# Attention and state-space layer followed by gathered product-key experts

A Trainium2 kernel in raw Bass, and a series of changes to it. Each change is traced through the code, then its result is given.

`startup` makes the projections and the state-space branch; `trunk` then walks `NT` = 8 prompt tiles of 128 tokens and a ninth tile of 64 sample tokens. Each tile has numbered front slots `f` (attention, output, heads, combine), and `fronts` runs those below `lead(t)` during the expert steps of the tile before, if there is one. In an expert step Pool gathers one table row per token into a six-slot ring `UV`, DVE takes the dot product with `x1`, ACT applies Gelu and the gate and builds a scaled identity `D`, and PE accumulates `D` times the value half into banks 6 and 7, which `dve_sum` adds to `x1`. For the ninth tile SP copies `x1`, `icur` and `gcur` into partitions 64 to 127, so that one step serves two experts, and Pool waits for these copies on `spread`. Only semaphores order the engines.

## The kernel

This version passes the check below. Parts that the changes do not touch are left out, as marked.

~~~python
import math
from contextlib import ExitStack
import numpy as np
import concourse.bass as bass
from concourse import mybir
from concourse.alu_op_type import AluOpType as ALU
F32 = mybir.dt.float32
I32 = mybir.dt.int32
U32 = mybir.dt.uint32
ACT = mybir.ActivationFunctionType
X = mybir.AxisListType.X
P = 128
DM = 1024
KC = DM // P
SEQ = 1024
NT = SEQ // P
DB, DS = 8, 8
SR = DB * DS
TR = SEQ + SR
DA = 512
H = 4
DQ = 64
DV = 128
G, C, SP_ = 32, 16, 64
GP = G // 2
L = 8
NCH = SEQ // L
NC = NCH + DB
PAST = 1024
PG = 8
EH = 8
TOP = 16
NK = EH * TOP
NKEY = 128
EPS = 1e-5
ALPHA = 2.0 ** 0.25
LAM_INIT = 0.8 - 0.6 * math.exp(0.0)
SLOPE = [2.0 ** (-8.0 * (h + 1) / H) for h in range(H)]
QSCALE = [DQ ** -0.5 / s for s in SLOPE]
MASKED = -1e34
LOW = -3.0e38
WB = SEQ - P
RING = 6
# ... lines 44 to 46 left out
MAGIC = 12582912.0
class Steps:
    def __init__(self, eng, sem):
        self.eng, self.sem, self.n = eng, sem, 0
    def __call__(self, ins):
        self.n += 1
        ins.then_inc(self.sem, 1)
        self.eng.wait_ge(self.sem, self.n)
    def restart(self):
        self.eng.sem_clear(self.sem)
        self.n = 0
def build(nc, a, o):
    top = ExitStack()
    with top:
        def alloc(ctx):
            def sb(name, shape, dt=F32):
                return ctx.enter_context(nc.sbuf_tensor(name, shape, dt))
            return sb
        sems = {}
        def sem(name):
            if name not in sems:
                sems[name] = top.enter_context(nc.semaphore(name))
            return sems[name]
# ... lines 70 to 74 left out
        psum = top.enter_context(nc.psum_tensor("psum", [P, 8, 512], F32))
        bank = [psum[:, i, :] for i in range(8)]
        scr_q = nc.dram_tensor("scr_q", (P, H, TR), F32, kind="Internal").ap()
        scr_s = nc.dram_tensor("scr_s", (P, H, TR), F32, kind="Internal").ap()
        scr_u = nc.dram_tensor("scr_u", (G, C, L, NC), F32, kind="Internal").ap()
        scr_y = nc.dram_tensor("scr_y", (G, C, L, NC), F32, kind="Internal").ap()
        startup(nc, a, o, alloc, sem, ident, kT, vrows, neglam, bank, scr_q, scr_u, scr_y, scr_s)
        trunk(nc, a, o, alloc, sem, ident, kT, vrows, neglam, bank, psum, scr_q, scr_s)
def startup(nc, a, o, alloc, sem, ident, kT, vrows, neglam, bank, scr_q, scr_u, scr_y, scr_s):
    with ExitStack() as ctx:
# ... lines 85 to 100 left out
        BB = sb("BB", [P, 2, GP, C])
        bigA = sb("bigA", [P, G * P])
        bigB = sb("bigB", [P, 2 * GP * NC])
        CP = sb("CP", [P, 2, GP, L + 1, C])
        EX = sb("EX", [P, 2, GP, NCH])
# ... lines 106 to 108 left out
        BP = bigA[:, :].rearrange("p (n i j c) -> p n i j c", n=2, i=GP, j=L)
        T = bigA[:, :].rearrange("p (g c) -> p g c", g=G)
        W = bigB[:, 0:2 * GP * P].rearrange("p (i n c) -> p i n c", i=GP, n=2)
        HP = bigB[:, :].rearrange("p (n i c) -> p n i c", n=2, i=GP)
        K0 = tAB[0:C, :, :].rearrange("c a b -> c (a b)").rearrange("c (g m d) -> c g m d", g=G, m=L)
        V = kT[:, :, :].rearrange("p h t -> p (h t)").rearrange("p (n i c) -> p n i c", n=2, i=GP)
        U = vrows[:, :, :].rearrange("p t n -> p (t n)")[:, 0:G * NC].rearrange("p (g n) -> p g n", g=G)
# ... lines 116 to 125 left out
        CHUNK = [(0, 384), (384, 384), (768, TR - 768)]
        BLOCKS = [6, 7, 0, 1, 2, 3, 4, 5]
        U0, Q0, K_0, G0, V_0 = 0, 12, 24, 42, 62
        def rows_of(t):
            return P if t < NT else SR
        def glu_block(b):
            return (32 * b, 32) if b < 4 else (NCH, DB)
        def w_slot(i):
            return w[:, i % 3, :, :], f"w_in{i % 3}", 16 * (i // 3 + 1)
        with nc.Block() as block:
            @block.sync
            def _(sp):
                def w_load(i):
                    if i >= 3:
                        sp.wait_ge(sem("w_done"), i - 2)
                    sp.dma_start(w[:, i % 3, :, :], a["w_in"][BLOCKS[i]]).then_inc(sem(f"w_in{i % 3}"), 16)
                def x_load(c):
                    t0, n = CHUNK[c]
                    sp.dma_start(xT[:, :, t0:t0 + n], a["x_T"][:, :, t0:t0 + n]).then_inc(sem(f"xT_in{c}"), 16)
                def k_out(n):
                    blk, t = divmod(n, NT + 1)
                    rows = rows_of(t)
                    dst = k_rows[t * P:t * P + P, :] if t < NT else ks_rows
                    sp.wait_ge(sem("k_row"), n + 1)
                    sp.dma_start(dst[:, 256 * blk:256 * blk + 256], krow[:rows, n % 3, :]).then_inc(sem(f"k_out{n % 3}"), 16)
                def v_out(n):
                    blk, t = divmod(n, NT + 1)
                    rows = rows_of(t)
                    dst = v_rows[t * P:t * P + P, :] if t < NT else vs_rows
                    sp.wait_ge(sem("v_row"), n + 1)
                    sp.dma_start(dst[:, 256 * blk:256 * blk + 256], vrows[:rows, t, 256 * blk:256 * blk + 256])\
                      .then_inc(sem("v_out"), 16)
# ... lines 158 to 225 left out
            @block.gpsimd
            def _(pool):
                pool.memset(ident[:, :], 0.0).then_inc(sem("id0"), 1)
                pool.wait_ge(sem("id0"), 1)
                pool.affine_select(out=ident[:, :], in_=ident[:, :], compare_op=ALU.not_equal, fill=1.0,
                                   base=0, pattern=[[-1, P]], channel_multiplier=1).then_inc(sem("ident"), 1)
                pool.wait_ge(sem("ss_Wps"), 8)
                pool.memset(T, 0.0).then_inc(sem("T_zero"), 1)
            @block.tensor
            def _(pe):
                def ring(n):
                    if n >= 4:
                        pe.wait_ge(sem("z_ev"), n - 3)
                    return bank[n % 4]
                def columns(n, i, q, c):
                    slot, name, value = w_slot(i)
                    t0, cols = CHUNK[c]
                    pe.wait_ge(sem(name), value)
                    pe.wait_ge(sem(f"xT_in{c}"), 16)
                    out = ring(n)
                    for k in range(KC):
                        last = pe.matmul(out[:, 0:cols], slot[:, k, P * (q % 2):P * (q % 2) + P], xT[:, k, t0:t0 + cols],
                                         start=k == 0, stop=k == KC - 1)
                    last.then_inc(sem("z_ps"), 1)
                def rows(n, i, t):
                    slot, name, value = w_slot(i)
                    pe.wait_ge(sem(name), value)
                    r = rows_of(t)
                    out = ring(n)
                    for k in range(KC):
                        last = pe.matmul(out[:r, 0:256], xT[:, k, t * P:t * P + r], slot[:, k, :], start=k == 0, stop=k == KC - 1)
                    last.then_inc(sem("z_ps"), 1)
                def k_columns(n):
                    r = rows_of(n % (NT + 1))
                    pe.wait_ge(sem("k_row"), n + 1)
                    if n < 2:
                        pe.wait_ge(sem("ss_y"), GP // 3 + 1)
                    else:
                        pe.wait_ge(sem("k_Tcopied"), n - 1)
                    for c in range(2):
                        last = pe.transpose(bank[4 + n % 2][:, c * P:c * P + r], krow[:r, n % 3, c * P:(c + 1) * P], ident[:r, :r])
                    last.then_inc(sem("k_T"), 1)
                for n in range(12):
                    columns(U0 + n, n // 6, n // 3, n % 3)
                    if n % 6 == 5:
                        pe.sem_inc(sem("w_done"), 1)
                pe.wait_ge(sem("ident"), 1)
                pe.wait_ge(sem("ss_BP"), 1)
                for r in range(8):
# ... lines 275 to 353 left out
            def _(act):
# ... lines 355 to 366 left out
                act.activation(s1[:, 8, :], s1[:, 7, :], ACT.Sin)
                act.activation(s1[:, 9, :], s1[:, 7, :], ACT.Sin, scale=0.5).then_inc(sem("ss_sin"), 1)
                def evict(n, u, scale):
                    q, c = divmod(u % 12, 3)
                    cols = CHUNK[c][1]
# ... lines 372 to 377 left out
                    else:
                        ins = act.activation(st[:, u % 3, 0:cols], bank[n % 4][:, 0:cols], ACT.Copy, scale=scale)
                    ins.then_inc(sem("z_ev"), 1)
                    act.wait_ge(sem("z_ev"), n + 1)
                    act.sem_inc(sem("st_row"), 1)
# ... lines 383 to 389 left out
                for i in range(GP):
                    act.wait_ge(sem("ss_Vps"), i + 1)
                    act.activation(V[:, :, i, :], bank[4 + i % 2][:, 0:2 * NC].rearrange("p (n c) -> p n c", n=2),
                                   ACT.Copy).then_inc(sem("ss_Vcopied"), 1)
                for u in range(12, 24):
                    evict(Q0 + u - 12, u, QSCALE[(u - 12) // 3])
# ... lines 396 to 403 left out
                for n in range(2 * (NT + 1)):
                    r = rows_of(n % (NT + 1))
                    act.wait_ge(sem("z_ps"), K_0 + n + 1)
                    if n >= 3:
                        act.wait_ge(sem(f"k_out{n % 3}"), 16 * (n // 3))
                        act.wait_ge(sem("k_T"), n - 2)
                    act.activation(krow[:r, n % 3, :], bank[(K_0 + n) % 4][:r, 0:256], ACT.Copy).then_inc(sem("z_ev"), 1)
                    act.wait_ge(sem("z_ev"), K_0 + n + 1)
                    act.sem_inc(sem("k_row"), 1)
# ... lines 413 to 431 left out
            def _(dve):
# ... lines 433 to 587 left out
                u2 = B[:, 1, :, :].rearrange("p i c -> p (i c)")[:, 0:P].rearrange("p (b i) -> p b i", b=DB)
                for q, (x0, x1, op) in enumerate(((h0r, h0i, ALU.subtract), (h0i, h0r, ALU.add))):
                    tt(u1, x0, p8[0], ALU.mult)
                    step(tt(u2, x1, p8[1], ALU.mult))
                    step(tt(u1, u1, u2, op))
                    step(tt(tB[:, q * P:(q + 1) * P].rearrange("p (b i) -> p b i", b=DB), u1,
                            V[:, q, :, NCH:NC].rearrange("p i b -> p b i"), ALU.add))
                dve.sem_inc(sem("ss_hs"), 1)
                for n in range(2 * (NT + 1)):
                    blk, t = divmod(n, NT + 1)
                    r = rows_of(t)
                    dve.wait_ge(sem("k_T"), n + 1)
                    dve.tensor_copy(kT[:, 2 * blk:2 * blk + 2, t * P:t * P + r],
# ... lines 601 to 616 left out
def trunk(nc, a, o, alloc, sem, ident, kT, vrows, neglam, bank, psum, scr_q, scr_s):
    with ExitStack() as ctx:
        sb = alloc(ctx)
        w_out = sb("w_out_sb", [P, KC, DM])
        keysT = sb("keysT", [P, 2 * EH, NKEY])
        wq = sb("wq", [P, 2, KC, 2 * NKEY])
        lng = sb("lng", [P, 4, DM])
        subg = sb("subg", [P, DV])
        gk = sb("gk", [P, 2])
        bias = sb("bias", [P, SEQ + DS])
        qT = sb("qT", [P, H, P])
        oT = qT
        sT = sb("sT_t", [P, 4, P])
        E = sb("E", [P, 2 * SEQ])
        aT = sb("aT", [P, KC, P])
        x1 = sb("x1", [P, 2, DM])
        junk = sb("junk", [P, DM], mybir.dt.bfloat16)
        UV = sb("UV", [P, RING, 2 * DM])
        D = sb("D", [P, RING, P])
        id2 = sb("id2", [P, SR])
        small = sb("small", [P, 64])
        bn = sb("bn", [P, 2, 6])
        mv = sb("mv", [P, 2])
        bn2 = sb("bn2", [P, 2, 6])
        mv2 = sb("mv2", [P, 2])
        qh = sb("qh", [P, 2 * NKEY])
        qTh = sb("qTh", [P, 2, P])
        sc = sb("sc", [P, 2, 2 * NKEY])
        sc2 = sb("sc2", [P, 2 * NKEY])
        cand = sb("cand", [P, TOP * TOP])
        vt = sb("vt", [P, 2 * EH, TOP])
        it = sb("it", [P, 2 * EH, TOP], U32)
        itf = sb("itf", [P, 2 * EH, TOP])
        best = sb("best", [P, EH, TOP])
        pos = sb("pos", [P, EH, TOP], U32)
        pf = sb("pf", [P, NK])
        key = sb("key", [P, NK])
# ... lines 654 to 656 left out
        iot = sb("iot", [P, TOP])
        acts = sb("acts", [P, RING])
        ge = sb("ge", [P, RING])
        wge = sb("wge", [P, RING])
        qbd = sb("qbd", [P, H, 64])
        vnew = sc[0:DS, :, :].rearrange("p a b -> p (a b)")
# ... lines 663 to 671 left out
        def S2(c, nk):
            return psum[:, 2 * c:2 * c + 2, :].rearrange("p b n -> p (b n)")[:, 0:nk]
        y_prompt = o[0].rearrange("b t d -> (b t) d")
        y_sample = o[1].rearrange("b t d -> (b t) d")
# ... lines 676 to 678 left out
        def wait(eng, name, value):
            if value > 0:
                eng.wait_ge(sem(name), value)
        def steps(t):
            return NK if t < NT else NK // 2
        def rows_of(t):
            return P if t < NT else SR
        def number(t, k):
            return NK * t + k
        def order(t):
            return range(EH) if t < NT else (0, 4, 1, 5, 2, 6, 3, 7)
        def groups(t):
            return ((0, 1), (1, 3), (3, 8)) if t < NT else ((0, 2), (2, 4), (4, 8))
        def group_of(t, k):
            p = k // TOP if t < NT else 2 * (k // TOP)
            return next(g for g, (p0, p1) in enumerate(groups(t)) if p < p1)
        def column(t, k):
            return k if t < NT else 2 * (k - k % TOP) + k % TOP
        def landed(n):
            return f"uv_in{n % RING}", 16 * (n // RING + 1)
        def sp_pages(sp, b, kind, half):
            for pg in range(4 * half, 4 * half + 4):
                page = sp.value_load(pages[0:1, PG * b + pg:PG * b + pg + 1], min_val=0, max_val=ku.shape[0] - 1)
                src, dst, name = (ku, Kst[:, pg // 4, pg % 4, :], f"s_K{half}") if kind == "k" else \
                    (vu, vrows[:, pg, :], "s_V")
                sp.dma_start(dst, src[bass.ds(page, 1), :, :].rearrange("g t n -> (g t) n")).then_inc(sem(name), 16)
        def sp_front(sp, t):
            wait(sp, "h_ready", 2 * t)
            rows = rows_of(t)
            sp.dma_start(qT[:, :, :rows], scr_q[:, :, t * P:t * P + rows]).then_inc(sem("q_in"), 16)
            sp.dma_start(sT[:, :, :rows], scr_s[:, :, t * P:t * P + rows]).then_inc(sem("sT_in"), 16)
# ... lines 710 to 722 left out
                        for half in range(2):
                            wait(sp, "s_KTps", 8 * b + 4 * half + 4)
                            sp_pages(sp, b + 1, "k", half)
                wait(sp, "s_KTps", 8 * DB)
            wait(sp, "y_out3", 16 * (t - 1))
            sp.dma_start(x1[:, t % 2, :], a["x_all"][t * P:(t + 1) * P, :]).then_inc(sem("xin"), 16)
            if t == 0:
                sp.dma_start(w_out[:, :, :], a["w_out"][0].rearrange("(k p) n -> p k n", p=P)).then_inc(sem("w_out_in"), 16)
                for n, name in enumerate(("ln1_g", "ln1_b", "ln2_g", "ln2_b")):
                    sp.dma_start(lng[:, n, :], a[name][0, :].partition_broadcast(P)).then_inc(sem("ln_in"), 16)
            for e in range(EH):
                wait(sp, "q_ps", 8 * t + e - 1)
                sp.dma_start(wq[:, e % 2, :, :], a["peer_w_q"][order(t)[e]]).then_inc(sem(f"wq_in{e % 2}"), 16)
                if t == NT and e == EH - 2:
                    sp_spread(sp, 0)
        def sp_spread(sp, g):
            if g == 0:
                wait(sp, "x1_ready", NT + 1)
                sp.dma_start(x1[SR:P, NT % 2, :], x1[0:SR, NT % 2, :]).then_inc(sem("spread"), 16)
            p0, p1 = groups(NT)[g]
            wait(sp, "cur_ready", 3 * NT + g + 1)
            for cur in (icur, gcur):
                pairs = cur[:, NT % 2, TOP * p0:TOP * p1].rearrange("p (q s k) -> p s q k", s=2, k=TOP)
                sp.dma_start(pairs[SR:P, 0, :, :], pairs[0:SR, 1, :, :]).then_inc(sem("spread"), 16)
        def pool_gather(pool, t, k):
            n = number(t, k)
            g = group_of(t, k)
            wait(pool, "cur_ready", 3 * t + g + 1)
            if t == NT:
                wait(pool, "spread", 16 + 32 * (g + 1))
            wait(pool, "vsum_done", n - RING + 1)
            pool.indirect_dma_start(out=UV[:, n % RING, :], out_offset=None, in_=table,
                                    in_offset=bass.IndirectOffsetOnAxis(ap=icur[:, t % 2, column(t, k):column(t, k) + 1], axis=0))\
                .then_inc(sem(f"uv_in{n % RING}"), 16)
        def pe_scores(pe, t, h):
            wait(pe, "q_in", 16 * t + 16)
            if h == 0:
                wait(pe, "sc_ready", EH * t)
            wait(pe, "aT_ready", 4 * t + h)
            nk = P * (t + 1)
            for c in range(2):
                for k0 in range(0, nk, 512):
                    n = min(512, nk - k0)
                    last = pe.matmul(bank[2 * c + k0 // 512][:, 0:n], qT[64 * c:64 * c + 64, h, :],
                                     kT[64 * c:64 * c + 64, h, k0:k0 + n], start=True, stop=True)
            last.then_inc(sem("scores"), 1)
        def pe_map_columns(pe, t, h):
            wait(pe, "map_ready", 4 * t + h + 1)
            nk = P * (t + 1)
            for j in range(t + 1):
                last = pe.transpose(bank[j // 4][:, j % 4 * P:(j % 4 + 1) * P], Ef[:, nk + j * P:nk + (j + 1) * P], ident[:, :])
            last.then_inc(sem("aT_ps"), 1)
        def pe_values(pe, t, h):
            wait(pe, "aT_ready", 4 * t + h + 1)
            for j in range(t + 1):
                last = pe.matmul(bank[4][:, h * DV:(h + 1) * DV], aT[:, j, :], vrows[:, j, h * DV:(h + 1) * DV],
                                 start=j == 0, stop=j == t)
            last.then_inc(sem("o_ready"), 1)
        def pe_sample_keys(pe, b, r):
            for pg in (2 * r, 2 * r + 1):
                if pg % 4 == 0:
                    wait(pe, f"s_K{pg // 4}", 64 * (b + 1))
                wait(pe, "s_KT", 8 * b + pg - 1)
                for h in range(H):
                    last = pe.transpose(bank[(3, 5)[pg % 2]][:, h * P:(h + 1) * P],
                                        Kst[:, pg // 4, pg % 4, h * P:(h + 1) * P], ident[:, :])
                last.then_inc(sem("s_KTps"), 1)
        def pe_sample_scores(pe, b, half):
            if half == 0:
                wait(pe, "q_in", 16 * NT + 16)
                wait(pe, "s_KT", 8 * b + 8)
                wait(pe, "s_qbd", b + 1)
                wait(pe, "s_Om", b)
            for e, (k0, n) in list(enumerate(((0, 512), (512, 512), (SEQ + DS * b, DS))))[half:2 * half + 1]:
                for h in range(H):
                    last = pe.matmul(bank[e][0:64, 0:n], qbd[:, h, :], kT[:, h, k0:k0 + n], start=h == 0, stop=h == H - 1)
            if half:
                last.then_inc(sem("s_scores"), 1)
        def pe_sample_map(pe, b):
            wait(pe, "s_exp", b + 1)
            for pg in range(PG):
                pe.transpose(bank[0][:, 64 * pg:64 * pg + 64], Ef[0:64, P * pg:P * pg + P], ident[0:64, 0:64])
            pe.transpose(bank[1][0:DS, 0:64], Ef[0:64, SEQ:SEQ + DS], ident[0:64, 0:64]).then_inc(sem("s_PTps"), 1)
        def pe_sample_values(pe, b):
            wait(pe, "s_PT", b + 1)
            wait(pe, "s_V", 128 * (b + 1))
            wait(pe, "vnew_in", 16 * (b + 1))
            for pg in range(PG):
                pe.matmul(bank[2][0:64, :], aT[:, pg, 0:64], vrows[:, pg, :], start=pg == 0, stop=False)
            pe.matmul(bank[2][0:64, :], PTn[:, :], vnew, start=False, stop=True).then_inc(sem("s_O"), 1)
        def pe_sample_sum(pe, b):
            wait(pe, "s_Om", b + 1)
            pe.matmul(bank[4][0:64, :], sel[:, 56 - DS * b:120 - DS * b], Ef[0:64, SEQ + 16:SEQ + 16 + DA],
                      start=b == 0, stop=b == DB - 1).then_inc(sem("s_acc"), 1)
        def pe_output(pe, t, r):
# ... lines 818 to 833 left out
            if r == 13:
                wait(pe, "x1_ready", t + 1)
                for k in range(KC):
                    last = pe.transpose(bank[2 + k // 4][:, k % 4 * P:k % 4 * P + rows], x1[:rows, t % 2, k * P:(k + 1) * P],
                                        ident[:rows, :rows])
                last.then_inc(sem("x1T_ps"), 1)
        def pe_head(pe, t, e, r):
            n = EH * t + e
            rows = rows_of(t)
            if r == 0:
                if e == 0:
                    wait(pe, "x1T_ready", t + 1)
                wait(pe, f"wq_in{e % 2}", 64 * t + 16 * (e // 2) + 16)
                wait(pe, "q_copied", n)
                for k in range(KC):
                    last = pe.matmul(bank[4][:rows, 0:2 * NKEY], aT[:, k, :rows], wq[:, e % 2, k, :], start=k == 0, stop=k == KC - 1)
                last.then_inc(sem("q_ps"), 1)
            if r == 2:
                wait(pe, "q_copied", n + 1)
                for c in range(2):
                    last = pe.transpose(bank[5][:, c * P:c * P + rows], qh[:rows, c * NKEY:(c + 1) * NKEY], ident[:rows, :rows])
                last.then_inc(sem("qT_ps"), 1)
            if r == 4:
                wait(pe, "sc_ready", n)
                wait(pe, "qT_ready", n + 1)
                wait(pe, "keys_ready", 1)
                for c in range(2):
                    last = pe.matmul(bank[0][:rows, c * NKEY:(c + 1) * NKEY], qTh[:, c, :rows], keysT[:, 2 * order(t)[e] + c, :],
                                     start=True, stop=True)
                last.then_inc(sem("sc_ps"), 1)
        def pe_front(pe, t, f):
            if t < NT:
                h, r = divmod(f, AT)
                if h < H:
# ... lines 868 to 871 left out
                    if r == 10:
                        pe_values(pe, t, h)
            else:
                b, r = divmod(f, ST)
                if 1 <= b <= DB and r == 2:
                    pe_sample_values(pe, b - 1)
                if 1 <= b <= DB and r == 4:
                    pe_sample_sum(pe, b - 1)
                if b < DB:
                    if r < 4:
                        pe_sample_keys(pe, b, r)
                    if r in (4, 5):
                        pe_sample_scores(pe, b, r - 4)
                if 1 <= b <= DB and r == 1:
                    pe_sample_map(pe, b - 1)
            pe_output(pe, t, f - base(t))
            for e, r in heads_at(t, f):
                pe_head(pe, t, e, r)
        def pe_expert(pe, t, k):
            n = number(t, k)
            rows = rows_of(t)
            if k == 0:
                wait(pe, "sum_read", t)
            pe.wait_ge(sem(landed(n)[0]), landed(n)[1])
            wait(pe, "diag_done", n + 1)
            for e in range(2):
                ins = pe.matmul(bank[6 + e][:rows, :], D[:, n % RING, :rows], UV[:, n % RING, DM + 512 * e:DM + 512 * e + 512],
                                start=k == 0, stop=k == steps(t) - 1)
            ins.then_inc(sem("vsum_done"), 1)
        def act_attention(act, t, h, r):
            nk = P * (t + 1)
            if r == 4:
                wait(act, "max_ready", 4 * t + h + 1)
                for c in range(2):
                    last = act.activation(Ef[:, c * nk:(c + 1) * nk], Ef[:, c * nk:(c + 1) * nk], ACT.Exp,
                                          bias=small[:, 2 + c:3 + c], accum_out=small[:, 4 + c:5 + c])
                last.then_inc(sem("exp_ready"), 1)
            if r == 9:
                wait(act, "aT_ps", 4 * t + h + 1)
                for j in range(0, t + 1, 4):
                    n = min(4, t + 1 - j)
                    last = act.activation(aT[:, j:j + n, :].rearrange("p k t -> p (k t)"), bank[j // 4][:, 0:n * P], ACT.Copy)
                last.then_inc(sem("aT_ready"), 1)
        def act_sample(act, b, r):
            if b < DB and r < 4:
                for pg in (2 * r, 2 * r + 1):
# ... lines 918 to 920 left out
                    act.activation(kT[:, :, pg * P:(pg + 1) * P], bank[(3, 5)[pg % 2]][:, :].rearrange("p (h t) -> p h t", h=H),
                                   ACT.Copy).then_inc(sem("s_KT"), 1)
            if 1 <= b <= DB and r == 0:
                wait(act, "s_max", b)
                act.activation(Ef[0:64, 0:SEQ + DS], Ef[0:64, 0:SEQ + DS], ACT.Exp, bias=small[0:64, 2:3],
                               accum_out=small[0:64, 4:5]).then_inc(sem("s_exp"), 1)
            if 1 <= b <= DB and r == 1:
                wait(act, "s_PTps", b)
                act.activation(aT[:, :, 0:64], bank[0][:, :].rearrange("p (g r) -> p g r", g=PG), ACT.Copy)
                act.activation(PTn[:, :], bank[1][0:DS, 0:64], ACT.Copy).then_inc(sem("s_PT"), 1)
        def act_output(act, t, r):
            rows = rows_of(t)
            if r == 1:
                wait(act, "ss_ready", t + 1)
# ... lines 935 to 938 left out
            if r == 14:
                wait(act, "x1T_ps", t + 1)
                for e in range(2):
                    last = act.activation(aT[:, 4 * e:4 * e + 4, :rows],
                                          bank[2 + e][:, :].rearrange("p (k t) -> p k t", k=4)[:, :, :rows], ACT.Copy)
                last.then_inc(sem("x1T_ready"), 1)
        def act_head(act, t, e, r):
            n = EH * t + e
            rows = rows_of(t)
            if r == 1:
                wait(act, "q_ps", n + 1)
                act.activation(qh[:rows, :], bank[4][:rows, 0:2 * NKEY], ACT.Square, accum_out=small[:rows, 24 + e:25 + e])\
                   .then_inc(sem("q_sq"), 1)
                wait(act, "q_sq", n + 1)
                act.activation(qh[:rows, :], bank[4][:rows, 0:2 * NKEY], ACT.Copy).then_inc(sem("q_copied"), 1)
            if r == 3:
                wait(act, "qT_ps", n + 1)
                act.activation(qTh[:, :, :rows], bank[5][:, 0:2 * P].rearrange("p (c t) -> p c t", c=2)[:, :, :rows], ACT.Copy)\
                   .then_inc(sem("qT_ready"), 1)
            if r == 5:
                wait(act, "sc_ps", n + 1)
                wait(act, "topk_done", n - 1)
                act.activation(sc[:rows, e % 2, :], bank[0][:rows, 0:2 * NKEY], ACT.Copy).then_inc(sem("sc_ready"), 1)
        def act_combine(act, t, g, r):
            rows = rows_of(t)
            p0, p1 = groups(t)[g]
            if r == 1:
                wait(act, "qs_ready", 3 * t + g + 1)
                act.activation(small[:rows, 40 + p0:40 + p1], small[:rows, 32 + p0:32 + p1], ACT.Sqrt).then_inc(sem("qr_ready"), 1)
            if r == 3:
                wait(act, "lg_ready", 3 * t + g + 1)
                act.activation(gcur[:rows, t % 2, TOP * p0:TOP * p1].rearrange("p (e k) -> p e k", k=TOP), best[:rows, p0:p1, :],
                               ACT.Exp).then_inc(sem("ex_ready"), 1)
        def act_front(act, t, f):
            if t < NT:
                h, r = divmod(f, AT)
                if h < H:
                    act_attention(act, t, h, r)
            else:
                act_sample(act, *divmod(f, ST))
            act_output(act, t, f - base(t))
            for e, r in heads_at(t, f):
                act_head(act, t, e, r)
            for g in range(3):
                act_combine(act, t, g, f - combine_at(t, g))
        def act_expert(act, t, k):
            n = number(t, k)
            j = n % RING
            rows = rows_of(t)
            wait(act, "dot_done", n + 1)
            act.activation(ge[:, j:j + 1], acts[:, j:j + 1], ACT.Gelu).then_inc(sem("gelu_done"), 1)
            wait(act, "gelu_done", n + 1)
            act.activation(wge[:, j:j + 1], ge[:, j:j + 1], ACT.Copy, scale=gcur[:, t % 2, column(t, k):column(t, k) + 1])\
               .then_inc(sem("gated"), 1)
            wait(act, "gated", n + 1)
            act.activation(D[:, j, :rows], ident[:, :] if rows == P else id2[:, :], ACT.Copy, scale=wge[:, j:j + 1])\
               .then_inc(sem("diag_done"), 1)
        def act_finish(act, t, part):
            if part == 0:
                wait(act, "var2_ready", t + 1)
                rows = rows_of(t)
                act.activation(small[:rows, 19:20], small[:rows, 18:19], ACT.Sqrt).then_inc(sem("sd2_ready"), 1)
            if part == 1:
                wait(act, "y_ready", t + 1)
                dst = y_prompt[t * P:(t + 1) * P, :] if t < NT else y_sample
                act.dma_start(dst, x1[:rows_of(t), t % 2, :]).then_inc(sem("y_out3"), 16)
        def dve_attention(dve, step, t, h, r):
            nk = P * (t + 1)
            if r in (2, 3):
                c = r - 2
                wait(dve, "aT_ps", 4 * t + h)
                wait(dve, "scores", 4 * t + h + 1)
                step(dve.tensor_tensor_reduce(out=Ef[:, c * nk:(c + 1) * nk], in0=S2(c, nk), in1=bias[:, SEQ - nk:SEQ],
                                              scale=SLOPE[h], scalar=LOW, op0=ALU.add, op1=ALU.max,
                                              accum_out=small[:, c:c + 1]))
                if c:
# ... lines 1015 to 1023 left out
        def dve_sample_setup(dve, step):
            wait(dve, "aT_ps", 4 * NT)
            step(dve.tensor_scalar(bias[0:64, 0:WB], bias[0:64, 0:WB], rowc[:, 6:7], None, ALU.add))
            step(dve.tensor_scalar(bias[0:64, WB:SEQ], bias[0:64, WB - P:WB], float(P), None, ALU.add))
            step(dve.tensor_scalar(bias[0:64, SEQ:], iot[0:64, 0:DS], rowc[:, 0:1], None, ALU.subtract))
            step(dve.tensor_scalar(wm[:, 0:DS], bias[0:64, SEQ:], 0.0, MASKED, ALU.is_gt, ALU.mult))
            step(dve.tensor_tensor(bias[0:64, SEQ:], bias[0:64, SEQ:], wm[:, 0:DS], ALU.add))
        def dve_sample(dve, step, b, r):
# ... lines 1032 to 1040 left out
            if b < DB and r == 5:
                wait(dve, "s_acc", b)
                wait(dve, "s_scores", b + 1)
                S = psum[0:64, 0:3, :].rearrange("p b n -> p (b n)")[:, 0:SEQ + DS]
# ... lines 1045 to 1059 left out
        def layer_norm(dve, step, x, rows, gain, stats, agg, col, var_sem, sd_sem, n, part):
            if part == 0:
                for e in range(2):
                    ins = dve.bn_stats(stats[:rows, e, :], x[:rows, 512 * e:512 * e + 512])
                step(ins)
                step(dve.bn_aggr(agg[:rows, :], stats[:rows, :, :].rearrange("p a b -> p (a b)")))
                dve.tensor_scalar(small[:rows, col:col + 1], agg[:rows, 1:2], EPS, None, ALU.add).then_inc(sem(var_sem), 1)
            if part == 1:
                wait(dve, sd_sem, n)
                step(dve.reciprocal(small[:rows, col + 1:col + 2], small[:rows, col + 1:col + 2]))
                step(dve.tensor_scalar(x[:rows, :], x[:rows, :], agg[:rows, 0:1], small[:rows, col + 1:col + 2],
                                       ALU.subtract, ALU.mult))
                wait(dve, "ln_in", 64)
                step(dve.tensor_tensor(x[:rows, :], x[:rows, :], lng[:rows, gain, :], ALU.mult))
            if part == 2:
                return dve.tensor_tensor(x[:rows, :], x[:rows, :], lng[:rows, gain + 1, :], ALU.add)
        def dve_output(dve, step, t, r):
# ... lines 1077 to 1088 left out
            if r == 2:
                wait(dve, "sr_ready", t + 1)
                step(dve.reciprocal(small[:rows, 12:16], small[:rows, 12:16]))
                for h in range(H):
                    ins = dve.scalar_tensor_tensor(out=Ef[:rows, h * DV:(h + 1) * DV], in0=Ef[:rows, h * DV:(h + 1) * DV],
                                                   scalar=small[:rows, 12 + h:13 + h], in1=subg[:rows, :],
                                                   op0=ALU.mult, op1=ALU.mult)
                ins.then_inc(sem("on_ready"), 1)
            if r == 4:
                wait(dve, "oT_ps", t + 1)
# ... lines 1099 to 1107 left out
            if r in (10, 11, 12):
                ins = layer_norm(dve, step, x, rows, 0, bn, mv, 16, "var_ready", "sd_ready", t + 1, r - 10)
                if r == 12:
                    ins.then_inc(sem("x1_ready"), 1)
        def dve_topk(dve, step, src, scratch, vals, idxs):
            step(dve.max(vals[:, 0:8], src))
            step(dve.max_index(idxs[:, 0:8], vals[:, 0:8], src))
            step(dve.match_replace(scratch, vals[:, 0:8], src, LOW))
            step(dve.max(vals[:, 8:16], scratch))
            step(dve.max_index(idxs[:, 8:16], vals[:, 8:16], scratch))
# ... lines 1118 to 1133 left out
        def dve_combine(dve, step, t, g, r):
# ... lines 1135 to 1141 left out
            def wide(v):
                return v.rearrange("p (e u) -> p e u", u=1).broadcast_to((rows, ng, TOP))
            if r == 0:
                wait(dve, "q_copied", EH * t + p1)
# ... lines 1146 to 1148 left out
            if r == 2:
                wait(dve, "qr_ready", 3 * t + g + 1)
                step(dve.reciprocal(scale, scale))
                step(dve.tensor_copy(top, best[:rows, p0:p1, 0]))
                step(dve.tensor_tensor(best[:rows, p0:p1, :], best[:rows, p0:p1, :], wide(top), ALU.subtract))
                dve.tensor_tensor(best[:rows, p0:p1, :], best[:rows, p0:p1, :], wide(scale), ALU.mult)\
                   .then_inc(sem("lg_ready"), 1)
            for c, (op, n) in enumerate(((ALU.logical_shift_right, 4), (ALU.bitwise_and, 15))):
# ... lines 1157 to 1178 left out
        def dve_front(dve, step, t, f):
            if t < NT:
                h, r = divmod(f, AT)
                if h < H:
                    dve_attention(dve, step, t, h, r)
            else:
                if f == 0:
                    dve_sample_setup(dve, step)
                dve_sample(dve, step, *divmod(f, ST))
            dve_output(dve, step, t, f - base(t))
            for e, r in heads_at(t, f):
                dve_head(dve, step, t, e, r)
            for g in range(3):
                dve_combine(dve, step, t, g, f - combine_at(t, g))
        def dve_expert(dve, t, k):
            n = number(t, k)
            dve.wait_ge(sem(landed(n)[0]), landed(n)[1])
            wait(dve, "dot_done", n)
            dve.tensor_tensor_reduce(out=junk[:, :], in0=UV[:, n % RING, 0:DM], in1=x1[:, t % 2, :], scale=1.0,
                                     scalar=0.0, op0=ALU.mult, op1=ALU.add, accum_out=acts[:, n % RING:n % RING + 1])\
               .then_inc(sem("dot_done"), 1)
        def dve_sum(dve, step, t):
            rows = rows_of(t)
            x = x1[:rows, t % 2, :]
            wait(dve, "vsum_done", number(t, steps(t)))
            wait(dve, "dot_done", number(t, steps(t)))
            for e in range(2):
                ins = dve.scalar_tensor_tensor(out=x[:, 512 * e:512 * e + 512], in0=x[:, 512 * e:512 * e + 512],
                                               scalar=ALPHA, in1=bank[6 + e][:rows, :], op0=ALU.mult, op1=ALU.add)
            step(ins)
            dve.sem_inc(sem("sum_read"), 1)
        def dve_finish(dve, step, t, part):
            ins = layer_norm(dve, step, x1[:, t % 2, :], rows_of(t), 2, bn2, mv2, 18, "var2_ready", "sd2_ready", t + 1, part)
            if part == 2:
                ins.then_inc(sem("y_ready"), 1)
        AT = 12
        ST = 6
        def base(t):
            return 4 * AT if t < NT else ST * DB + 6
        def heads_from(t, e):
            return base(t) + 15 + (5 if t < NT else 4) * e
        def heads_at(t, f):
            return [(e, f - heads_from(t, e)) for e in range(EH) if 0 <= f - heads_from(t, e) < 10]
        def combine_at(t, g):
            return heads_from(t, groups(t)[g][1] - 1) + 10
        def lead(t):
            return combine_at(t, 0) + 5
        def fronts(t, k):
            own = [(t, lead(t) + k)]
            return own + [(t + 1, k - NK + lead(t + 1))] if t < NT and k >= NK - lead(t + 1) else own
        with nc.Block() as block:
            @block.sync
            def _(sp):
                sp.dma_start(pages[:, :], a["page_table"].rearrange("(o b) g -> o (b g)", o=1)).then_inc(sem("pages_in"), 16)
                sp.dma_start(keysT[:, :, :], a["peer_keys"]).then_inc(sem("keys_in"), 16)
                with nc.allow_non_contiguous_dma(reason="1 KB in all"):
                    sp.dma_start(gk[:, :], a["peer_q_g"][0].rearrange("(c d) -> d c", c=2)).then_inc(sem("keys_in"), 16)
                sp.dma_start(subg[:, :], a["attn_subln_g"][0, :].partition_broadcast(P)).then_inc(sem("keys_in"), 16)
                for t in range(NT + 1):
                    sp_front(sp, t)
                sp_spread(sp, 1)
                sp_spread(sp, 2)
                sp.wait_ge(sem("y_out3"), 16 * (NT + 1))
            @block.gpsimd
            def _(pool):
                pool.iota(Ef[:, 0:SEQ].bitcast(I32), [[1, SEQ]], base=P - SEQ, channel_multiplier=-1).then_inc(sem("iota"), 1)
                pool.iota(iot_i, [[1, TOP]], base=0, channel_multiplier=0).then_inc(sem("iota"), 1)
                pool.iota(rowi[:, :], [[0, 2]], base=0, channel_multiplier=1).then_inc(sem("iota"), 1)
                pool.memset(qbd[:, :, :], 0.0).then_inc(sem("iota"), 1)
                for t in range(NT + 1):
                    for k in range(steps(t)):
                        pool_gather(pool, t, k)
            @block.tensor
            def _(pe):
                for f in range(lead(0)):
                    pe_front(pe, 0, f)
                for t in range(NT + 1):
                    for k in range(steps(t)):
                        for u, f in fronts(t, k):
                            pe_front(pe, u, f)
                        pe_expert(pe, t, k)
            @block.scalar
            def _(act):
                for f in range(lead(0)):
                    act_front(act, 0, f)
                for t in range(NT + 1):
                    for k in range(steps(t)):
                        act_expert(act, t, k)
                        for u, f in fronts(t, k):
                            act_front(act, u, f)
                        if t and k in (4, 7):
                            act_finish(act, t - 1, (k - 4) // 3)
                act_finish(act, NT, 0)
                act_finish(act, NT, 1)
            @block.vector
            def _(dve):
# ... lines 1275 to 1280 left out
                step(dve.tensor_copy(iot[:, :], iot_i))
                step(dve.tensor_tensor(id2[:, :], ident[:, 0:SR], ident[:, SR:P], ALU.add))
                step(dve.tensor_scalar(subg[:, :], subg[:, :], 1.0 - LAM_INIT, None, ALU.mult))
                for c in range(2):
# ... lines 1285 to 1319 left out
_INS = ["x_all", "x_T", "cache_k", "cache_v", "page_table", "w_in", "lambdas", "attn_subln_g", "ssm_prm", "ssm_d",
        "ssm_w_glu", "ssm_b_glu", "w_out", "ln1_g", "ln1_b", "peer_w_q", "peer_q_g", "peer_keys", "peer_uv",
        "ln2_g", "ln2_b"]
_OUTS = [(1, SEQ, DM), (DB, DS, DM), (1, 1, SEQ, H, 2, DQ), (1, 1, SEQ, H, DV), (1, 1, G, SP_), (1, 1, G, SP_),
         (1, DB, DS, H, 2, DQ), (1, DB, DS, H, DV), (1, DB, G, SP_), (1, DB, G, SP_)]
def kernel(**inputs):
# ... lines 1326 to 1352 left out
    for n in _INS:
        arrays[f"in_{n}"] = data[n]
        ins[n] = nc.dram_tensor(f"in_{n}", data[n].shape, _mybir.dt.from_np(data[n].dtype), kind="ExternalInput").ap()
    outs = [nc.dram_tensor(f"out_{i}", shape, _mybir.dt.float32, kind="ExternalOutput").ap()
# ... lines 1357 to 1361 left out
~~~

## The check

Each version is built for the chip and then run in the instruction-level simulator with its race detector on. The run must end, and the outputs must be finite and agree with the reference within bounds. A version can fail by a data race (a PSUM bank conflict among them), a semaphore race, a deadlock, NaN or inf, wrong values, a read of memory that it has not written, or a refusal by the build. The simulator fills memory that was never written with NaN and refuses most reads of bytes that still belong to an earlier tile.

## Change 1, to the kernel above

~~~diff
--- before.py
+++ after.py
@@ -632,7 +632,7 @@
         x1 = sb("x1", [P, 2, DM])
         junk = sb("junk", [P, DM], mybir.dt.bfloat16)
         UV = sb("UV", [P, RING, 2 * DM])
-        D = sb("D", [P, RING, P])
+        D = sb("D", [P, RING, SR])
         id2 = sb("id2", [P, SR])
         small = sb("small", [P, 64])
         bn = sb("bn", [P, 2, 6])
@@ -889,14 +889,16 @@
                 pe_head(pe, t, e, r)
         def pe_expert(pe, t, k):
             n = number(t, k)
-            rows = rows_of(t)
             if k == 0:
                 wait(pe, "sum_read", t)
             pe.wait_ge(sem(landed(n)[0]), landed(n)[1])
             wait(pe, "diag_done", n + 1)
             for e in range(2):
-                ins = pe.matmul(bank[6 + e][:rows, :], D[:, n % RING, :rows], UV[:, n % RING, DM + 512 * e:DM + 512 * e + 512],
-                                start=k == 0, stop=k == steps(t) - 1)
+                for r in range(2):
+                    q = 64 * (e ^ r)
+                    ins = pe.matmul(bank[6 + r][q:q + 64, :], D[64 * r:64 * r + 64, n % RING, :],
+                                    UV[64 * r:64 * r + 64, n % RING, DM + 512 * e:DM + 512 * e + 512],
+                                    start=k == 0, stop=k == steps(t) - 1)
             ins.then_inc(sem("vsum_done"), 1)
         def act_attention(act, t, h, r):
             nk = P * (t + 1)
@@ -984,14 +986,13 @@
         def act_expert(act, t, k):
             n = number(t, k)
             j = n % RING
-            rows = rows_of(t)
             wait(act, "dot_done", n + 1)
             act.activation(ge[:, j:j + 1], acts[:, j:j + 1], ACT.Gelu).then_inc(sem("gelu_done"), 1)
             wait(act, "gelu_done", n + 1)
             act.activation(wge[:, j:j + 1], ge[:, j:j + 1], ACT.Copy, scale=gcur[:, t % 2, column(t, k):column(t, k) + 1])\
                .then_inc(sem("gated"), 1)
             wait(act, "gated", n + 1)
-            act.activation(D[:, j, :rows], ident[:, :] if rows == P else id2[:, :], ACT.Copy, scale=wge[:, j:j + 1])\
+            act.activation(D[:, j, :], id2[:, :], ACT.Copy, scale=wge[:, j:j + 1])\
                .then_inc(sem("diag_done"), 1)
         def act_finish(act, t, part):
             if part == 0:
@@ -1198,14 +1199,17 @@
                                      scalar=0.0, op0=ALU.mult, op1=ALU.add, accum_out=acts[:, n % RING:n % RING + 1])\
                .then_inc(sem("dot_done"), 1)
         def dve_sum(dve, step, t):
-            rows = rows_of(t)
-            x = x1[:rows, t % 2, :]
+            x = x1[:, t % 2, :]
             wait(dve, "vsum_done", number(t, steps(t)))
             wait(dve, "dot_done", number(t, steps(t)))
+            halves = ((0, 0), (1, 1)) if t < NT else ((0, 0), (0, 1))
             for e in range(2):
-                ins = dve.scalar_tensor_tensor(out=x[:, 512 * e:512 * e + 512], in0=x[:, 512 * e:512 * e + 512],
-                                               scalar=ALPHA, in1=bank[6 + e][:rows, :], op0=ALU.mult, op1=ALU.add)
-            step(ins)
+                for d, r in halves:
+                    q = 64 * (e ^ r)
+                    out = x[64 * d:64 * d + 64, 512 * e:512 * e + 512]
+                    scale = ALPHA if t < NT or r == 0 else 1.0
+                    step(dve.scalar_tensor_tensor(out=out, in0=out, scalar=scale, in1=bank[6 + r][q:q + 64, :],
+                                                  op0=ALU.mult, op1=ALU.add))
             dve.sem_inc(sem("sum_read"), 1)
         def dve_finish(dve, step, t, part):
             ins = layer_norm(dve, step, x1[:, t % 2, :], rows_of(t), 2, bn2, mv2, 18, "var2_ready", "sd2_ready", t + 1, part)
@@ -1222,7 +1226,7 @@
         def combine_at(t, g):
             return heads_from(t, groups(t)[g][1] - 1) + 10
         def lead(t):
-            return combine_at(t, 0) + 5
+            return combine_at(t, 1) + 5
         def fronts(t, k):
             own = [(t, lead(t) + k)]
             return own + [(t + 1, k - NK + lead(t + 1))] if t < NT and k >= NK - lead(t + 1) else own
~~~

The change splits each expert step's matmuls into four 64-row pieces across banks 6 and 7, narrows `D` to `SR` columns, makes `dve_sum` combine the pieces, and starts experts after the second combine group. Two things are to be checked: whether `dve_sum` adds each piece to its own rows and columns of `x1`, and whether `spread` at 48 proves the `x1` and group 0 copies landed.

`pe_expert` puts token half `r` and column half `e` into bank `6 + r` at partition `64 * (e ^ r)`. `dve_sum` computes the same `q` and reads `bank[6 + r][q:q + 64, :]`. For prompt tiles `d` equals `r`, so each piece meets its own rows and its own 512 columns. For the last tile both pieces go to rows 0 to 63, first with `ALPHA`, then with 1.0, each in a `step`. This place holds.

`sp_spread(sp, 0)` sends 48 to `spread`, and `sp_spread(sp, 1)` sends 32 more after `cur_ready` 26. `lead(8)` is now 91 + 5 = 96. ACT's group 1 slots, f = 92 and 94, therefore run in steps 124 and 126 of tile 7, with no gather of tile 8 before them, and no wait of SP before group 1's copies depends on Pool passing 48.

So group 1's copies can be in flight while Pool waits. The Trainium skill's page "DMA: Bandwidth & Descriptors" says that a copy's engines each add 1, and that copies sharing a semaphore fill each other's counts. Then 48 does not prove that `x1` or group 0 has landed: a semaphore race.

Verdict: it fails with a semaphore race.

Result: the version failed with a semaphore race.

~~~text
SemaphoreRace: SP (I-4513) increments semaphore 177:spread from 48 to 64 and is not ordered after Pool (I-9641)'s wait for it >= 48, which can be met by SP (I-4506) (incremented it to 16), SP (I-4508) (incremented it to 32), SP (I-4509) (incremented it to 48) and also by SP (I-4508) (incremented it to 32), SP (I-4509) (incremented it to 48) and this update: on hardware the wait may pass after either.
~~~

## Change 2, to the kernel above

~~~diff
--- before.py
+++ after.py
@@ -632,7 +632,7 @@
         x1 = sb("x1", [P, 2, DM])
         junk = sb("junk", [P, DM], mybir.dt.bfloat16)
         UV = sb("UV", [P, RING, 2 * DM])
-        D = sb("D", [P, RING, P])
+        D = sb("D", [P, RING, SR])
         id2 = sb("id2", [P, SR])
         small = sb("small", [P, 64])
         bn = sb("bn", [P, 2, 6])
@@ -743,13 +743,13 @@
             wait(sp, "cur_ready", 3 * NT + g + 1)
             for cur in (icur, gcur):
                 pairs = cur[:, NT % 2, TOP * p0:TOP * p1].rearrange("p (q s k) -> p s q k", s=2, k=TOP)
-                sp.dma_start(pairs[SR:P, 0, :, :], pairs[0:SR, 1, :, :]).then_inc(sem("spread"), 16)
+                sp.dma_start(pairs[SR:P, 0, :, :], pairs[0:SR, 1, :, :]).then_inc(sem(f"spread{g}"), 16)
         def pool_gather(pool, t, k):
             n = number(t, k)
             g = group_of(t, k)
             wait(pool, "cur_ready", 3 * t + g + 1)
             if t == NT:
-                wait(pool, "spread", 16 + 32 * (g + 1))
+                wait(pool, f"spread{g}", 32 if g else 48)
             wait(pool, "vsum_done", n - RING + 1)
             pool.indirect_dma_start(out=UV[:, n % RING, :], out_offset=None, in_=table,
                                     in_offset=bass.IndirectOffsetOnAxis(ap=icur[:, t % 2, column(t, k):column(t, k) + 1], axis=0))\
@@ -889,14 +889,16 @@
                 pe_head(pe, t, e, r)
         def pe_expert(pe, t, k):
             n = number(t, k)
-            rows = rows_of(t)
             if k == 0:
                 wait(pe, "sum_read", t)
             pe.wait_ge(sem(landed(n)[0]), landed(n)[1])
             wait(pe, "diag_done", n + 1)
             for e in range(2):
-                ins = pe.matmul(bank[6 + e][:rows, :], D[:, n % RING, :rows], UV[:, n % RING, DM + 512 * e:DM + 512 * e + 512],
-                                start=k == 0, stop=k == steps(t) - 1)
+                for r in range(2):
+                    q = 64 * (e ^ r)
+                    ins = pe.matmul(bank[6 + r][q:q + 64, :], D[64 * r:64 * r + 64, n % RING, :],
+                                    UV[64 * r:64 * r + 64, n % RING, DM + 512 * e:DM + 512 * e + 512],
+                                    start=k == 0, stop=k == steps(t) - 1)
             ins.then_inc(sem("vsum_done"), 1)
         def act_attention(act, t, h, r):
             nk = P * (t + 1)
@@ -984,14 +986,13 @@
         def act_expert(act, t, k):
             n = number(t, k)
             j = n % RING
-            rows = rows_of(t)
             wait(act, "dot_done", n + 1)
             act.activation(ge[:, j:j + 1], acts[:, j:j + 1], ACT.Gelu).then_inc(sem("gelu_done"), 1)
             wait(act, "gelu_done", n + 1)
             act.activation(wge[:, j:j + 1], ge[:, j:j + 1], ACT.Copy, scale=gcur[:, t % 2, column(t, k):column(t, k) + 1])\
                .then_inc(sem("gated"), 1)
             wait(act, "gated", n + 1)
-            act.activation(D[:, j, :rows], ident[:, :] if rows == P else id2[:, :], ACT.Copy, scale=wge[:, j:j + 1])\
+            act.activation(D[:, j, :], id2[:, :], ACT.Copy, scale=wge[:, j:j + 1])\
                .then_inc(sem("diag_done"), 1)
         def act_finish(act, t, part):
             if part == 0:
@@ -1198,14 +1199,17 @@
                                      scalar=0.0, op0=ALU.mult, op1=ALU.add, accum_out=acts[:, n % RING:n % RING + 1])\
                .then_inc(sem("dot_done"), 1)
         def dve_sum(dve, step, t):
-            rows = rows_of(t)
-            x = x1[:rows, t % 2, :]
+            x = x1[:, t % 2, :]
             wait(dve, "vsum_done", number(t, steps(t)))
             wait(dve, "dot_done", number(t, steps(t)))
+            halves = ((0, 0), (1, 1)) if t < NT else ((0, 0), (0, 1))
             for e in range(2):
-                ins = dve.scalar_tensor_tensor(out=x[:, 512 * e:512 * e + 512], in0=x[:, 512 * e:512 * e + 512],
-                                               scalar=ALPHA, in1=bank[6 + e][:rows, :], op0=ALU.mult, op1=ALU.add)
-            step(ins)
+                for d, r in halves:
+                    q = 64 * (e ^ r)
+                    out = x[64 * d:64 * d + 64, 512 * e:512 * e + 512]
+                    scale = ALPHA if t < NT or r == 0 else 1.0
+                    step(dve.scalar_tensor_tensor(out=out, in0=out, scalar=scale, in1=bank[6 + r][q:q + 64, :],
+                                                  op0=ALU.mult, op1=ALU.add))
             dve.sem_inc(sem("sum_read"), 1)
         def dve_finish(dve, step, t, part):
             ins = layer_norm(dve, step, x1[:, t % 2, :], rows_of(t), 2, bn2, mv2, 18, "var2_ready", "sd2_ready", t + 1, part)
@@ -1222,7 +1226,7 @@
         def combine_at(t, g):
             return heads_from(t, groups(t)[g][1] - 1) + 10
         def lead(t):
-            return combine_at(t, 0) + 5
+            return combine_at(t, 1) + 5
         def fronts(t, k):
             own = [(t, lead(t) + k)]
             return own + [(t + 1, k - NK + lead(t + 1))] if t < NT and k >= NK - lead(t + 1) else own
~~~

The change splits expert matmuls into 64-row pieces that `dve_sum` combines, starts experts after the second combine group, and gives the `icur` and `gcur` copies a `spread{g}` semaphore per group. Two things are to be checked: whether every value `pool_gather` awaits on `spread{g}` equals the increments `sp_spread` sends there, and whether each matmul's `start` flag leaves the other pieces' sums in banks 6 and 7 intact.

`sp_spread(sp, 0)` issues three copies. The `x1` copy still ends in `.then_inc(sem("spread"), 16)`; only the `icur` and `gcur` copies go to `spread0`, which gets 16 + 16 = 32. Groups 1 and 2 send 32 each to `spread1` and `spread2`, equal to their waits. For group 0 `pool_gather` awaits 48, and `spread0` ends at 32.

The pieces take partitions 0 to 63 and 64 to 127 of banks 6 and 7, one each. By the Trainium skill's page "PSUM — Partial Sum Buffer", a first matmul clears written-bits only in the bank and 32-partition quadrants it writes. No `start` touches another piece, so this place holds.

Pool therefore stops before gather 1024. `dve_expert` for that step waits for its landing, `pe_expert` for `sum_read` 8, which `dve_sum` raises only behind that `dve_expert`, ACT waits for `dot_done` 1025, and SP waits for `cur_ready` 27, whose ACT slots fall in steps 12 and 14 of this tile. Nothing can move: a deadlock. Nothing awaits the `x1` copy either, but the read of it in `dve_expert` stands behind gather 1024 and is never reached.

Verdict: it deadlocks.

Result: the version deadlocked.

~~~text
DeadlockException: Deadlock detected!
simulate(): machine quiescent with 15 timeline(s) still parked — deadlock:
  Core 0: PL is stuck at I-9641 (EventSemaphore, just before kernel.py:754): spread0 (Sem179) is 32 and must be >= 48. Everything found on this core that adds to it has run; SP I-4509 (DMACopy, kernel.py:746) is the last in pr
~~~

## Change 3, to the kernel above

~~~diff
--- before.py
+++ after.py
@@ -632,7 +632,7 @@
         x1 = sb("x1", [P, 2, DM])
         junk = sb("junk", [P, DM], mybir.dt.bfloat16)
         UV = sb("UV", [P, RING, 2 * DM])
-        D = sb("D", [P, RING, P])
+        D = sb("D", [P, RING, SR])
         id2 = sb("id2", [P, SR])
         small = sb("small", [P, 64])
         bn = sb("bn", [P, 2, 6])
@@ -738,18 +738,18 @@
         def sp_spread(sp, g):
             if g == 0:
                 wait(sp, "x1_ready", NT + 1)
-                sp.dma_start(x1[SR:P, NT % 2, :], x1[0:SR, NT % 2, :]).then_inc(sem("spread"), 16)
+                sp.dma_start(x1[SR:P, NT % 2, :], x1[0:SR, NT % 2, :]).then_inc(sem("spread0"), 16)
             p0, p1 = groups(NT)[g]
             wait(sp, "cur_ready", 3 * NT + g + 1)
             for cur in (icur, gcur):
                 pairs = cur[:, NT % 2, TOP * p0:TOP * p1].rearrange("p (q s k) -> p s q k", s=2, k=TOP)
-                sp.dma_start(pairs[SR:P, 0, :, :], pairs[0:SR, 1, :, :]).then_inc(sem("spread"), 16)
+                sp.dma_start(pairs[SR:P, 0, :, :], pairs[0:SR, 1, :, :]).then_inc(sem(f"spread{g}"), 16)
         def pool_gather(pool, t, k):
             n = number(t, k)
             g = group_of(t, k)
             wait(pool, "cur_ready", 3 * t + g + 1)
             if t == NT:
-                wait(pool, "spread", 16 + 32 * (g + 1))
+                wait(pool, f"spread{g}", 32 if g else 48)
             wait(pool, "vsum_done", n - RING + 1)
             pool.indirect_dma_start(out=UV[:, n % RING, :], out_offset=None, in_=table,
                                     in_offset=bass.IndirectOffsetOnAxis(ap=icur[:, t % 2, column(t, k):column(t, k) + 1], axis=0))\
@@ -889,14 +889,16 @@
                 pe_head(pe, t, e, r)
         def pe_expert(pe, t, k):
             n = number(t, k)
-            rows = rows_of(t)
             if k == 0:
                 wait(pe, "sum_read", t)
             pe.wait_ge(sem(landed(n)[0]), landed(n)[1])
             wait(pe, "diag_done", n + 1)
             for e in range(2):
-                ins = pe.matmul(bank[6 + e][:rows, :], D[:, n % RING, :rows], UV[:, n % RING, DM + 512 * e:DM + 512 * e + 512],
-                                start=k == 0, stop=k == steps(t) - 1)
+                for r in range(2):
+                    q = 64 * (e ^ r)
+                    ins = pe.matmul(bank[6 + r][q:q + 64, :], D[64 * r:64 * r + 64, n % RING, :],
+                                    UV[64 * r:64 * r + 64, n % RING, DM + 512 * e:DM + 512 * e + 512],
+                                    start=k == 0, stop=k == steps(t) - 1)
             ins.then_inc(sem("vsum_done"), 1)
         def act_attention(act, t, h, r):
             nk = P * (t + 1)
@@ -984,14 +986,13 @@
         def act_expert(act, t, k):
             n = number(t, k)
             j = n % RING
-            rows = rows_of(t)
             wait(act, "dot_done", n + 1)
             act.activation(ge[:, j:j + 1], acts[:, j:j + 1], ACT.Gelu).then_inc(sem("gelu_done"), 1)
             wait(act, "gelu_done", n + 1)
             act.activation(wge[:, j:j + 1], ge[:, j:j + 1], ACT.Copy, scale=gcur[:, t % 2, column(t, k):column(t, k) + 1])\
                .then_inc(sem("gated"), 1)
             wait(act, "gated", n + 1)
-            act.activation(D[:, j, :rows], ident[:, :] if rows == P else id2[:, :], ACT.Copy, scale=wge[:, j:j + 1])\
+            act.activation(D[:, j, :], id2[:, :], ACT.Copy, scale=wge[:, j:j + 1])\
                .then_inc(sem("diag_done"), 1)
         def act_finish(act, t, part):
             if part == 0:
@@ -1198,14 +1199,17 @@
                                      scalar=0.0, op0=ALU.mult, op1=ALU.add, accum_out=acts[:, n % RING:n % RING + 1])\
                .then_inc(sem("dot_done"), 1)
         def dve_sum(dve, step, t):
-            rows = rows_of(t)
-            x = x1[:rows, t % 2, :]
+            x = x1[:, t % 2, :]
             wait(dve, "vsum_done", number(t, steps(t)))
             wait(dve, "dot_done", number(t, steps(t)))
+            halves = ((0, 0), (1, 1)) if t < NT else ((0, 0), (0, 1))
             for e in range(2):
-                ins = dve.scalar_tensor_tensor(out=x[:, 512 * e:512 * e + 512], in0=x[:, 512 * e:512 * e + 512],
-                                               scalar=ALPHA, in1=bank[6 + e][:rows, :], op0=ALU.mult, op1=ALU.add)
-            step(ins)
+                for d, r in halves:
+                    q = 64 * (e ^ r)
+                    out = x[64 * d:64 * d + 64, 512 * e:512 * e + 512]
+                    scale = ALPHA if t < NT or r == 0 else 1.0
+                    step(dve.scalar_tensor_tensor(out=out, in0=out, scalar=scale, in1=bank[6 + r][q:q + 64, :],
+                                                  op0=ALU.mult, op1=ALU.add))
             dve.sem_inc(sem("sum_read"), 1)
         def dve_finish(dve, step, t, part):
             ins = layer_norm(dve, step, x1[:, t % 2, :], rows_of(t), 2, bn2, mv2, 18, "var2_ready", "sd2_ready", t + 1, part)
@@ -1222,7 +1226,7 @@
         def combine_at(t, g):
             return heads_from(t, groups(t)[g][1] - 1) + 10
         def lead(t):
-            return combine_at(t, 0) + 5
+            return combine_at(t, 1) + 5
         def fronts(t, k):
             own = [(t, lead(t) + k)]
             return own + [(t + 1, k - NK + lead(t + 1))] if t < NT and k >= NK - lead(t + 1) else own
~~~

The change splits expert matmuls into 64-row pieces that `dve_sum` combines, starts experts after the second combine group, and moves all of `sp_spread`'s copies to per-group semaphores. Two things are to be checked: whether the waits of 48 and 32 in `pool_gather` cover exactly the copies each group needs, and whether `dve_sum` reads each piece at the bank and partitions where `pe_expert` wrote it.

`spread0` receives the `x1`, `icur` and `gcur` copies of group 0, 48 in all; `spread1` and `spread2` receive two copies each, 32. Each wait equals the whole total of its semaphore, so it passes only when every copy has counted in full. `lead(8)` = 96 lets group 1's copies start while Pool waits for 48, but they count on `spread1`. Group 0 comes first, at steps 0 to 15, so its wait covers `x1` for the later groups. `dve_expert` reads `x1` after the landed gather, and `act_expert` reads `gcur` after `dot_done`, so both follow Pool's wait.

`pe_expert` writes (`e`, `r`) = (0, 0) and (1, 0) to bank 6 at partitions 0 and 64, and (1, 1) and (0, 1) to bank 7 at 0 and 64. `dve_sum` uses the same bank and `q`. Prompt tiles take `d` = `r`; the last tile adds both halves to rows 0 to 63, with `ALPHA` once and 1.0 once. `vsum_done` precedes these reads, and `sum_read` holds the next tile's `start`. The longer `lead` moves slots only to earlier steps, and group 2, combined from step 20 of a prompt tile and step 11 of the last, is awaited at steps 48 and 32. Both places hold.

Verdict: it passes the check.

Result: the version passed the check.

## Change 4, on top of change 3

~~~diff
--- before.py
+++ after.py
@@ -738,18 +738,18 @@
         def sp_spread(sp, g):
             if g == 0:
                 wait(sp, "x1_ready", NT + 1)
-                sp.dma_start(x1[SR:P, NT % 2, :], x1[0:SR, NT % 2, :]).then_inc(sem("spread0"), 16)
+                sp.dma_start(x1[SR:P, NT % 2, :], x1[0:SR, NT % 2, :]).then_inc(sem("spread"), 16)
             p0, p1 = groups(NT)[g]
             wait(sp, "cur_ready", 3 * NT + g + 1)
             for cur in (icur, gcur):
                 pairs = cur[:, NT % 2, TOP * p0:TOP * p1].rearrange("p (q s k) -> p s q k", s=2, k=TOP)
-                sp.dma_start(pairs[SR:P, 0, :, :], pairs[0:SR, 1, :, :]).then_inc(sem(f"spread{g}"), 16)
+                sp.dma_start(pairs[SR:P, 0, :, :], pairs[0:SR, 1, :, :]).then_inc(sem("spread"), 16)
         def pool_gather(pool, t, k):
             n = number(t, k)
             g = group_of(t, k)
             wait(pool, "cur_ready", 3 * t + g + 1)
             if t == NT:
-                wait(pool, f"spread{g}", 32 if g else 48)
+                wait(pool, "spread", 16 + 32 * (g + 1))
             wait(pool, "vsum_done", n - RING + 1)
             pool.indirect_dma_start(out=UV[:, n % RING, :], out_offset=None, in_=table,
                                     in_offset=bass.IndirectOffsetOnAxis(ap=icur[:, t % 2, column(t, k):column(t, k) + 1], axis=0))\
@@ -1226,7 +1226,7 @@
         def combine_at(t, g):
             return heads_from(t, groups(t)[g][1] - 1) + 10
         def lead(t):
-            return combine_at(t, 1) + 5
+            return combine_at(t, 0) + 5
         def fronts(t, k):
             own = [(t, lead(t) + k)]
             return own + [(t + 1, k - NK + lead(t + 1))] if t < NT and k >= NK - lead(t + 1) else own
~~~

The change returns all of `sp_spread`'s copies to the one semaphore `spread` with cumulative waits, and starts experts after the first combine group again. Two things are to be checked: whether `spread` at 48 in `pool_gather` proves that the `x1` and group 0 copies have landed, and whether the order that `fronts` now gives lets every engine's waits be met.

`spread` gets 48 from the `x1`, `icur` and `gcur` copies, then 32 for each later group. `lead(8)` is 83 + 5 = 88, so ACT's group 1 slots, f = 92 and 94, are steps 4 and 6 of tile 8. They follow `act_expert` of step 0, which needs `dot_done` 1025, hence gather 1024, hence Pool past 48. Group 1's copies wait for `cur_ready` 26, after that work, so only the first three copies can meet 48. Group 2's slots, f = 108 and 110, are steps 20 and 22, behind step 16, whose gather needed 80.

SP reaches `sp_spread(sp, 0)` after `q_ps` 69, which head 4 raises at f = 85. `x1_ready` 9 comes from f = 66 and group 0's combine starts at 83; all lie below 88, in tile 7's steps. SP then waits for `q_ps` 70, which head 5 raises at f = 89, step 1, and the gathers of this tile before it belong to group 0. Group 1 is first awaited at step 16 and combined from step 3; group 2 is awaited at step 32 and combined from step 19. Apart from PE's wait for `sum_read` at step 0, which `dve_sum` raises in DVE's step 2, no wait needs a later step.

Verdict: it passes the check.

Result: the version passed the check.

## Change 5, on top of change 3

~~~diff
--- before.py
+++ after.py
@@ -1199,17 +1199,14 @@
                                      scalar=0.0, op0=ALU.mult, op1=ALU.add, accum_out=acts[:, n % RING:n % RING + 1])\
                .then_inc(sem("dot_done"), 1)
         def dve_sum(dve, step, t):
-            x = x1[:, t % 2, :]
+            rows = rows_of(t)
+            x = x1[:rows, t % 2, :]
             wait(dve, "vsum_done", number(t, steps(t)))
             wait(dve, "dot_done", number(t, steps(t)))
-            halves = ((0, 0), (1, 1)) if t < NT else ((0, 0), (0, 1))
             for e in range(2):
-                for d, r in halves:
-                    q = 64 * (e ^ r)
-                    out = x[64 * d:64 * d + 64, 512 * e:512 * e + 512]
-                    scale = ALPHA if t < NT or r == 0 else 1.0
-                    step(dve.scalar_tensor_tensor(out=out, in0=out, scalar=scale, in1=bank[6 + r][q:q + 64, :],
-                                                  op0=ALU.mult, op1=ALU.add))
+                ins = dve.scalar_tensor_tensor(out=x[:, 512 * e:512 * e + 512], in0=x[:, 512 * e:512 * e + 512],
+                                               scalar=ALPHA, in1=bank[6 + e][:rows, :], op0=ALU.mult, op1=ALU.add)
+            step(ins)
             dve.sem_inc(sem("sum_read"), 1)
         def dve_finish(dve, step, t, part):
             ins = layer_norm(dve, step, x1[:, t % 2, :], rows_of(t), 2, bn2, mv2, 18, "var2_ready", "sd2_ready", t + 1, part)
@@ -1226,7 +1223,7 @@
         def combine_at(t, g):
             return heads_from(t, groups(t)[g][1] - 1) + 10
         def lead(t):
-            return combine_at(t, 1) + 5
+            return combine_at(t, 0) + 5
         def fronts(t, k):
             own = [(t, lead(t) + k)]
             return own + [(t + 1, k - NK + lead(t + 1))] if t < NT and k >= NK - lead(t + 1) else own
~~~

The change makes `dve_sum` add one full-row slice of bank `6 + e` per half of `x1`, and starts experts after the first combine group, while `pe_expert` keeps its four 64-row pieces. Two things are to be checked: whether bank `6 + e` holds the complete sum for the rows and columns `dve_sum` updates, and whether gathers wait for their own group's `spread{g}` copies under the shorter `lead`.

`pe_expert` writes bank 6 with token half 0 only: columns 0 to 511 at partitions 0 to 63 and columns 512 to 1023 at partitions 64 to 127. Bank 7 holds token half 1: columns 512 to 1023 at partitions 0 to 63 and columns 0 to 511 at 64 to 127. `dve_sum` now reads `bank[6 + e][:rows, :]` for column half `e`, as if a bank held one column half for all rows.

For `e` = 0, rows 0 to 63 are right, but rows 64 to 127 receive the other token half's columns 512 to 1023. For `e` = 1, rows 0 to 63 receive the sums of tokens 64 to 127, and rows 64 to 127 receive their own columns 0 to 511. In the last tile `rows` is 64, so each column half gets one of its two pieces and the other is lost.

`spread0` totals 48 and `spread1` and `spread2` 32 each, equal to the waits whatever `lead` is, so the gathers are ordered.

Verdict: it gives wrong values.

Result: the version gave wrong values.

~~~text
output 0 (1, 1024, 1024): relative error 2.884e-01 (under 2e-2 is asked for); farthest at (0, 592, 913): -35.765987396240234 for 27.535682678222656
output 1 (8, 8, 1024): relative error 1.678e-01 (under 2e-2 is asked for); farthest at (0, 3, 21): 22.726049423217773 for -8.473755836486816
output 2 (1, 1, 1024, 4, 2, 64): relative error 4.292e-07 (under 2e-2 is asked for); farthest at (0, 0, 707, 0, 1, 44): -3.3673269748687744 for -3.3673229217529297
output 3 (1, 1, 1024, 4, 128): relative error 4.287e-07 (under 2e-2 is asked for); farthest at (0, 0, 979, 0, 39): 0.7665226459503174 for 0.7665205001831055
output 4 (1, 1, 32, 64): relative error 9.321e-05 (under 2e-2 is asked for); farthest at (0, 0, 4, 14): 0.0258721224963665 for 0.02588052488863468
[cut]
~~~

## Change 6, on top of change 4

~~~diff
--- before.py
+++ after.py
@@ -738,7 +738,7 @@
         def sp_spread(sp, g):
             if g == 0:
                 wait(sp, "x1_ready", NT + 1)
-                sp.dma_start(x1[SR:P, NT % 2, :], x1[0:SR, NT % 2, :]).then_inc(sem("spread"), 16)
+                sp.dma_start(x1[SR:P, NT % 2, :], x1[0:SR, NT % 2, :]).then_inc(sem("spread0"), 16)
             p0, p1 = groups(NT)[g]
             wait(sp, "cur_ready", 3 * NT + g + 1)
             for cur in (icur, gcur):
@@ -1226,7 +1226,7 @@
         def combine_at(t, g):
             return heads_from(t, groups(t)[g][1] - 1) + 10
         def lead(t):
-            return combine_at(t, 0) + 5
+            return combine_at(t, 1) + 5
         def fronts(t, k):
             own = [(t, lead(t) + k)]
             return own + [(t + 1, k - NK + lead(t + 1))] if t < NT and k >= NK - lead(t + 1) else own
~~~

The change moves the `x1` copy in `sp_spread` from `spread` to `spread0`, and starts experts after the second combine group. Two things are to be checked: whether some wait orders the `x1` copy before the `dve_expert` reads of that buffer, and whether the copies left on `spread` add up to every value `pool_gather` awaits.

The `x1` copy increments `spread0`, and no wait names that semaphore. `dve_expert` reads `x1[:, t % 2, :]` after `landed(n)` and `dot_done` only, so no wait on the copy's own semaphore orders it before that read. That read stands behind gather 1024, however, and so behind Pool's first wait on `spread`.

The copies left on `spread` total 32 after group 0, 64 after group 1 and 96 after group 2, against waits of 48, 80 and 112. `lead(8)` is now 96. Head 5 at f = 89 and ACT's group 1 slots at f = 92 and 94 run in tile 7's steps, so SP passes `q_ps` 70 and `cur_ready` 26 and issues both group 1 copies without Pool passing 48.

With four copies of 16 in flight, any three make 48: both of group 0 and one of group 1, or one of group 0 and both of group 1. The Trainium skill's page "DMA: Bandwidth & Descriptors" gives copies from one queue no completion order. Pool can pass with group 0's `icur` not landed, a semaphore race. The wait for 112 exceeds 96, but Pool meets it only at step 32.

Verdict: it fails with a semaphore race.

Result: the version failed with a semaphore race.

~~~text
SemaphoreRace: Pool (I-9641) waits for semaphore $179 spread >= 48, which can be met by SP (I-4508) (incremented it to 16), SP (I-4509) (incremented it to 32), SP (I-4513) (incremented it to 48) and also by SP (I-4509) (incremented it to 32), SP (I-4513) (incremented it to 48), SP (I-4514) (incremented it to 64): on hardware the wait may pass after either.
~~~
